# A change to a kernel

A Trainium2 kernel in raw Bass for eight cores. Each change is traced through the code before it is run; then its result is given, and at the end why.

## The reference

~~~python
import jax, jax.numpy as jnp
from jax import lax
import numpy as np
D_MODEL = 2048
BATCH = 4
SEQ = 8192
DEPTH = 1
D_MIX = D_MODEL
D_RET = D_MIX // 2
D_SGU = D_MIX - D_RET
RET_HEADS = 8
RET_HEAD_DIM = D_RET // RET_HEADS
SGU_GROUPS = 8
SGU_GROUP_DIM = D_SGU // SGU_GROUPS
CHUNK = 128
D_FF = 5632
ROPE_BASE = 10000.0
EPS = 1e-6
D_PROJ = 4 * D_RET + 2 * D_SGU
kernel_name = "hybrid_retention_sgu_macaron_layer"
def rmsnorm(x, g):
    xf = x.astype(jnp.float32)
    y = xf * lax.rsqrt(jnp.mean(xf * xf, axis=-1, keepdims=True) + EPS)
    return (y * g.astype(jnp.float32)).astype(x.dtype)
def layernorm_nobias(x, g):
    xf = x.astype(jnp.float32)
    mu = jnp.mean(xf, axis=-1, keepdims=True)
    xc = xf - mu
    y = xc * lax.rsqrt(jnp.mean(xc * xc, axis=-1, keepdims=True) + EPS)
    return (y * g.astype(jnp.float32)).astype(x.dtype)
def swiglu(x, w_gate, w_up, w_down):
    return (jax.nn.silu(x @ w_gate) * (x @ w_up)) @ w_down
def rotary(x, positions):
    half = x.shape[-1] // 2
    inv_freq = ROPE_BASE ** (-jnp.arange(half, dtype=jnp.float32) / half)
    ang = positions.astype(jnp.float32)[..., None] * inv_freq
    cos = jnp.cos(ang)[:, :, None, :]
    sin = jnp.sin(ang)[:, :, None, :]
    xf = x.astype(jnp.float32)
    x1, x2 = xf[..., :half], xf[..., half:]
    return jnp.concatenate([x1 * cos - x2 * sin, x1 * sin + x2 * cos], axis=-1)
def retention_chunkwise(q, k, v):
    b, s, h, d = q.shape
    n = s // CHUNK
    log_gamma = jnp.log1p(-jnp.exp2(-5.0 - jnp.arange(h, dtype=jnp.float32)))
    idx = jnp.arange(CHUNK, dtype=jnp.float32)
    rel = idx[:, None] - idx[None, :]
    causal = rel >= 0
    decay_in = jnp.where(causal[None], jnp.exp(log_gamma[:, None, None] * jnp.where(causal, rel, 0.0)[None]), 0.0)
    xi = jnp.exp(log_gamma[None, :] * (idx + 1.0)[:, None])
    zeta = jnp.exp(log_gamma[None, :] * (CHUNK - 1.0 - idx)[:, None])
    chunk_decay = jnp.exp(log_gamma * CHUNK)
    qc = q.reshape(b, n, CHUNK, h, d)
    kc = k.reshape(b, n, CHUNK, h, d)
    vc = v.reshape(b, n, CHUNK, h, d)
    scores = jnp.einsum('bnchd,bnmhd->bnhcm', qc, kc) * decay_in[None, None]
    inner = jnp.einsum('bnhcm,bnmhe->bnche', scores, vc)
    kv = jnp.einsum('bnmhd,bnmhe->bnhde', kc * zeta[None, None, :, :, None], vc)
    def step(state, kv_n):
        return state * chunk_decay[None, :, None, None] + kv_n, state
    _, prev = lax.scan(step, jnp.zeros((b, h, d, d), jnp.float32), jnp.moveaxis(kv, 1, 0))
    prev = jnp.moveaxis(prev, 0, 1)
    cross = jnp.einsum('bnchd,bnhde->bnche', qc * xi[None, None, :, :, None], prev)
    return (inner + cross).reshape(b, s, h, d)
def spatial_gating(u, v, norm_g, w_s, b_s):
    b, s, _ = u.shape
    n = s // CHUNK
    v = layernorm_nobias(v, norm_g)
    vc = v.reshape(b, n, CHUNK, SGU_GROUPS, SGU_GROUP_DIM)
    mask = jnp.tril(jnp.ones((CHUNK, CHUNK), dtype=bool))
    w = jnp.where(mask[None], w_s, jnp.zeros((), w_s.dtype))
    mixed = jnp.einsum('gts,bnsgc->bntgc', w, vc) + b_s.T[None, None, :, :, None]
    return u * mixed.reshape(b, s, D_SGU)
def setup_inputs(seed: int = 0) -> dict:
    key = jax.random.key(seed)
    ks = jax.random.split(key, 20)
    f32 = jnp.float32
    def normal(k, shape, scale):
        return jax.random.normal(k, shape, f32) * scale
    def gain(k, dim):
        return 1.0 + 0.05 * jax.random.normal(k, (DEPTH, dim), f32)
    x = jax.random.normal(ks[0], (BATCH, SEQ, D_MODEL), f32)
    positions = jnp.broadcast_to(jnp.arange(SEQ, dtype=jnp.int32)[None, :], (BATCH, SEQ))
    return {
        "x": x,
        "positions": positions,
        "ffn1_pre_g": gain(ks[1], D_MODEL),
        "ffn1_w_gate": normal(ks[2], (DEPTH, D_MODEL, D_FF), D_MODEL ** -0.5),
        "ffn1_w_up": normal(ks[3], (DEPTH, D_MODEL, D_FF), D_MODEL ** -0.5),
        "ffn1_w_down": normal(ks[4], (DEPTH, D_FF, D_MODEL), D_FF ** -0.5),
        "ffn1_post_g": gain(ks[5], D_MODEL),
        "mix_pre_g": gain(ks[6], D_MODEL),
        "w_in": normal(ks[7], (DEPTH, D_MODEL, D_PROJ), D_MODEL ** -0.5),
        "ret_norm_g": gain(ks[8], D_RET),
        "sgu_norm_g": gain(ks[9], D_SGU),
        "sgu_w_s": normal(ks[10], (DEPTH, SGU_GROUPS, CHUNK, CHUNK), 0.05),
        "sgu_b_s": 1.0 + 0.1 * jax.random.normal(ks[11], (DEPTH, SGU_GROUPS, CHUNK), f32),
        "w_out": normal(ks[12], (DEPTH, D_MIX, D_MODEL), D_MIX ** -0.5),
        "mix_post_g": gain(ks[13], D_MODEL),
        "ffn2_pre_g": gain(ks[14], D_MODEL),
        "ffn2_w_gate": normal(ks[15], (DEPTH, D_MODEL, D_FF), D_MODEL ** -0.5),
        "ffn2_w_up": normal(ks[16], (DEPTH, D_MODEL, D_FF), D_MODEL ** -0.5),
        "ffn2_w_down": normal(ks[17], (DEPTH, D_FF, D_MODEL), D_FF ** -0.5),
        "ffn2_post_g": gain(ks[18], D_MODEL),
    }
def reference(x, positions, ffn1_pre_g, ffn1_w_gate, ffn1_w_up, ffn1_w_down, ffn1_post_g,
              mix_pre_g, w_in, ret_norm_g, sgu_norm_g, sgu_w_s, sgu_b_s, w_out, mix_post_g,
              ffn2_pre_g, ffn2_w_gate, ffn2_w_up, ffn2_w_down, ffn2_post_g):
    b, s, _ = x.shape
    split_at = [D_RET, 2 * D_RET, 3 * D_RET, 4 * D_RET, 4 * D_RET + D_SGU]
    for l in range(DEPTH):
        h = swiglu(rmsnorm(x, ffn1_pre_g[l]), ffn1_w_gate[l], ffn1_w_up[l], ffn1_w_down[l])
        x = x + 0.5 * rmsnorm(h, ffn1_post_g[l])
        h = rmsnorm(x, mix_pre_g[l])
        z = h @ w_in[l]
        q, k, v, g, u, vs = jnp.split(z, split_at, axis=-1)
        q = q.reshape(b, s, RET_HEADS, RET_HEAD_DIM)
        k = k.reshape(b, s, RET_HEADS, RET_HEAD_DIM)
        v = v.reshape(b, s, RET_HEADS, RET_HEAD_DIM).astype(jnp.float32)
        q = rotary(q, positions) * (RET_HEAD_DIM ** -0.5)
        k = rotary(k, positions)
        ret = retention_chunkwise(q, k, v)
        ret = layernorm_nobias(ret, ret_norm_g[l].reshape(RET_HEADS, RET_HEAD_DIM))
        ret = ret.reshape(b, s, D_RET).astype(x.dtype) * jax.nn.silu(g)
        sgu = spatial_gating(jax.nn.gelu(u), jax.nn.gelu(vs), sgu_norm_g[l], sgu_w_s[l], sgu_b_s[l])
        mix = jnp.concatenate([ret, sgu], axis=-1) @ w_out[l]
        x = x + rmsnorm(mix, mix_post_g[l])
        h = swiglu(rmsnorm(x, ffn2_pre_g[l]), ffn2_w_gate[l], ffn2_w_up[l], ffn2_w_down[l])
        x = x + 0.5 * rmsnorm(h, ffn2_post_g[l])
    return x
~~~

## The kernel

This version passes the check below. Parts that the changes do not touch are left out, as marked.

~~~python
import numpy as np
import ml_dtypes
from contextlib import ExitStack
import concourse.bass as bass
import concourse.mybir as mybir
from concourse.bass_utils import run_bass_kernel_spmd
F32 = mybir.dt.float32
BF16 = mybir.dt.bfloat16
I32 = mybir.dt.int32
AF = mybir.ActivationFunctionType
ALU = mybir.AluOpType
AX = mybir.AxisListType
D = 2048
# ... lines 14 to 24 left out
KB = 1024
# ... lines 26 to 28 left out
class Sched:
# ... lines 30 to 34 left out
    def add(self, eng, fn, reads=(), writes=(), dma_sem=None):
# ... lines 36 to 63 left out
        chan = eng if dma_sem is None else dma_sem
        for r in reads:
            self.rd.setdefault(r, {})[chan] = op.id
        if dma_sem is not None:
# ... lines 68 to 75 left out
    def finalize(self):
        ops = self.ops
        for op in ops:
            real = []
            best = {}
            for d in op.deps:
                p = ops[d]
                if p.dma_sem is None and p.eng == op.eng and op.eng in ("pe", "sp"):
                    continue
                c = p.eng if p.dma_sem is None else p.dma_sem
# ... lines 86 to 93 left out
        for op in ops:
            if op.dma_sem is not None:
# ... lines 96 to 101 left out
        for op in ops:
# ... lines 103 to 108 left out
            for s, v in need.items():
# ... lines 110 to 112 left out
                op.waits.append((s, v))
        self.dma_totals = dcnt
def _consts():
# ... lines 116 to 122 left out
    scale = f(128.0 ** -0.5)
# ... lines 124 to 138 left out
def build(NPG, NMA, NMB):
# ... lines 140 to 179 left out
    G.Q = sb("Q", [128, 68 * 256])
    G.E = sb("E", [128, 24 * 256])
# ... lines 182 to 204 left out
    def emit(sc, engname, e):
        for op in sc.ops:
# ... lines 207 to 211 left out
            if op.sig is not None:
                ins.then_inc(sems[op.sig[0]], 16 if op.dma_sem is not None else 1)
# ... lines 214 to 241 left out
def emit_program(sc, G, CST, seq):
    A = sc.add
# ... lines 244 to 250 left out
    def carve(loc, shape, dt):
        name, off = loc
        t = TEN[name]
        n = int(np.prod(shape[1:]))
        if dt == BF16:
            v = t[:, off // 4: off // 4 + n // 2].bitcast(BF16)
        elif dt == I32:
            v = t[:, off // 4: off // 4 + n].bitcast(I32)
        else:
            v = t[:, off // 4: off // 4 + n]
        if len(shape) == 3:
            v = v.rearrange("p (a b) -> p a b", a=shape[1])
        return v
    def KL(loc, n):
        return K(loc[0], loc[1], n)
    psrr = [0]
    held = set()
# ... lines 268 to 273 left out
    def dma(eng, out, in_, sem, reads=(), writes=()):
        return A(eng, lambda e, o=out, i=in_: e.dma_start(out=o, in_=i), reads=reads, writes=writes, dma_sem=sem)
    bgq = []
    def tick(n=1):
        for _ in range(n):
            while bgq:
                try:
                    next(bgq[0])
                    break
                except StopIteration:
                    bgq.pop(0)
    def bg_drain():
        while bgq:
            tick()
    cl = []
    def cload(out, in_, name):
        dma("sp", out, in_, "const", writes=[(name,)])
        cl.append((name,))
# ... lines 292 to 302 left out
    def sgu_weights():
        for g in range(NH):
            loc = ("P", 68 * KB + (g % 2) * 512)
            wtmp = carve(loc, [128, 128], F32)
            dma("act", wtmp, G.SGU_W[g], "misc%d" % (g % 2), writes=KL(loc, 512))
            b = ps_next()
            A("pe", lambda e, b=b, w=wtmp: e.transpose(out=PS[b][:, 0:128], in_=w, identity=IDF[:]),
              reads=KL(loc, 512) + [("IDF",)], writes=[("ps", b)])
# ... lines 311 to 314 left out
    def seq_gu(f, split):
        for p in list(range(NSP)) * 2 + list(range(NSP, NPR)) if split else range(NPR):
            for m in ("g", "u"):
                for part in ("A", "B"):
                    wq.append((m, f, p, part))
    def seq_down(f):
        for s in range(2):
# ... lines 322 to 329 stand in the diff
        seq_down(0)
        for s in range(2):
            if kind == "p":
                for b in KV_ORDER:
                    wq.append(("in", b, s, "p"))
            else:
                for b in MIX_ORDER:
                    wq.append(("in", b, s, "m"))
                for b in range(8):
                    wq.append(("out", b, s))
# ... lines 340 to 350 left out
    for key in wq:
        bk = base(key)
        if key[0] in ("g", "u"):
            fresh.append(bk not in made)
            if key[3] == "B":
                made.add(bk)
        else:
            fresh.append(bk not in made)
# ... lines 359 to 376 left out
    for i, key in enumerate(wq):
# ... lines 378 to 389 left out
        elif key[0] == "d":
            _, f, cb, fb, _ = key
# ... lines 392 to 442 left out
    def conv_gu(i, key):
# ... lines 444 to 451 left out
        def scale(st, loc, k0, kc):
# ... lines 453 to 468 left out
        for ui in unit_of[i]:
            k0 = unit_of[i].index(ui) * nk
            loc, st = unit_take(ui)
# ... lines 472 to 492 left out
    def conv_down(i, key):
        sl = slot_of[i]
        slv = WSL[sl][:].bitcast(BF16)
        for h, ui in enumerate(unit_of[i]):
            loc, st = unit_take(ui)
            ks = KL(loc, 8 * KB)
            o = slv[:, h * 2048:(h + 1) * 2048]
            si = st.rearrange("p a b -> p (a b)")
# ... lines 501 to 505 left out
        _, f, cb, fb, _ = key
        n = min(8, NFC - fb * 8) * 512
        wstore(G.SD[f][cb][fb][:, 0:n], sl, n, ("d", f, cb, fb))
    def conv_mix(i, key):
# ... lines 510 to 512 left out
        for h, ui in enumerate(unit_of[i]):
            loc, st = unit_take(ui)
            if key[0] == "in":
                for kc in range(4):
# ... lines 517 to 520 left out
                    if kc % 2 == 0:
                        A("act", lambda e, o=o, st=st, kc=kc, c=c: e.activation(out=o, in_=st[:, kc, :], func=AF.Copy,
                                                                               scale=GPRE["mpre"][:, c:c + 1]),
# ... lines 524 to 528 left out
            else:
                o = slv[:, h * 1024:(h + 1) * 1024]
                si = st.rearrange("p a b -> p (a b)")
# ... lines 532 to 554 left out
    def w_issue(i):
# ... lines 556 to 566 left out
        if key[0] in ("g", "u"):
            m, f, p, part = key
# ... lines 569 to 571 left out
        elif key[0] == "d":
            _, f, cb, fb, _ = key
# ... lines 574 to 597 left out
    def col(base_, s, t):
        c = base_ + s * 4 + t
        return ST[:, c:c + 1]
    def load_gs(key):
        dma("act", carve(("E", 16 * KB), [128, D], F32), G.GV[key].partition_broadcast(128), "gs", writes=K("E", 16 * KB, 8 * KB))
    GSv = carve(("E", 16 * KB), [128, D], F32)
    GSK = K("E", 16 * KB, 8 * KB)
    def r1_ops(s, t, nparts, mul):
        c0 = SSP(s, t)
        A("dve", lambda e: e.reduce_sum(out=col(64, s, t), in_=ST[:, c0:c0 + nparts], axis=AX.X),
          reads=[("ssp", s, t)], writes=[("r1", s, t)])
        bias = EPST if mul == 1.0 else EPS4
        A("act", lambda e: e.activation(out=col(64, s, t), in_=col(64, s, t), func=AF.Sqrt, bias=bias[:, 0:1],
                                        scale=1.0 / (D * mul * mul)), reads=[("r1", s, t), ("EPST",), ("EPS4",)], writes=[("r1", s, t)])
        A("dve", lambda e: e.reciprocal(out=col(64, s, t), in_=col(64, s, t)), reads=[("r1", s, t)], writes=[("r1", s, t)])
    def xprime(s, t, hloc, xloc):
        h = carve(hloc, [128, D], F32)
        x = carve(xloc, [128, D], F32)
        A("dve", lambda e: e.scalar_tensor_tensor(out=x, in0=h, scalar=col(64, s, t), in1=x, op0=ALU.mult, op1=ALU.add),
          reads=KL(hloc, 8 * KB) + [("r1", s, t)] + KL(xloc, 8 * KB), writes=KL(xloc, 8 * KB))
    def r2_ops(s, t, xloc, jloc):
        x = carve(xloc, [128, D], F32)
        j = carve(jloc, [128, D], BF16)
        A("act", lambda e: e.activation(out=j, in_=x, func=AF.Square, accum_out=col(72, s, t)),
          reads=KL(xloc, 8 * KB), writes=KL(jloc, 4 * KB) + [("s2", s, t)])
        A("act", lambda e: e.activation(out=col(80, s, t), in_=col(72, s, t), func=AF.Sqrt, bias=EPST[:, 0:1], scale=1.0 / D),
          reads=[("s2", s, t), ("EPST",)], writes=[("r2", s, t)])
        A("dve", lambda e: e.reciprocal(out=col(80, s, t), in_=col(80, s, t)), reads=[("r2", s, t)], writes=[("r2", s, t)])
    def xload(xloc, xsrc):
        src, keys = xsrc
        dma("act", carve(xloc, [128, D], F32), src, "xt_%s_%d" % xloc, reads=keys, writes=KL(xloc, 8 * KB))
    def xstore(xloc, xdst):
        dst, keys = xdst
        dma("act", dst, carve(xloc, [128, D], F32), "xo_%s_%d" % xloc, reads=KL(xloc, 8 * KB), writes=keys)
    evn = [0]
    def evac_copy(out, in_, reads, writes):
        evn[0] += 1
        if evn[0] % 2 == 0:
# ... lines 636 to 645 stand in the diff
        def st2(t):
            hl = hlocf(t)
            xn = (hl[0], hl[1] + 4 * KB)
            r2_ops(s, t, XT[t % 2], xn)
            x = carve(XT[t % 2], [128, D], F32)
            o = carve(xn, [128, D], BF16)
            A("act", lambda e: e.activation(out=o, in_=x, func=AF.Copy, scale=col(80, s, t)),
              reads=KL(XT[t % 2], 8 * KB) + [("r2", s, t)], writes=KL(xn, 4 * KB))
            if xdstf is not None:
                xstore(XT[t % 2], xdstf(t))
        def st3(t):
            hl = hlocf(t)
            xn = (hl[0], hl[1] + 4 * KB)
            xv = carve(xn, [128, D], BF16)
            xl = xntf(t)
            ov = carve(xl, [128, D], BF16)
            for half in range(2):
                b = ps_next()
                pb = PS[b][:].bitcast(BF16)
                for k8 in range(8):
                    kc = half * 8 + k8
                    A("pe", lambda e, pb=pb, k8=k8, kc=kc: e.transpose(out=pb[:, k8 * 128:(k8 + 1) * 128],
# ... lines 668 to 679 stand in the diff
        x = [carve(l, [128, D], F32).rearrange("p (k q c) -> p k q c", q=2, c=128) for l in xlocs]
        b11, b21 = x[0][:, :, 0, :], x[0][:, :, 1, :]
        b12, b22 = x[1][:, :, 0, :], x[1][:, :, 1, :]
        forms = [(b11, b22, ALU.add), (b11, None, None), (b12, b22, ALU.subtract), (b21, b11, ALU.subtract),
                 (b22, None, None), (b11, b12, ALU.add), (b21, b22, ALU.add)]
        xk = KL(xlocs[0], 8 * KB) + KL(xlocs[1], 8 * KB)
        Qs = G.Q[:, s * 8192:s * 8192 + 7168].bitcast(BF16).rearrange("p (m k n) -> p m k n", m=7, k=8)
        bank = {}
        def add(m):
            cl_ = CBL[m % 4]
            o = carve(cl_, [128, 8, 128], BF16)
            f0, f1, op = forms[m]
            if op is None:
                A("act", lambda e: e.activation(out=o, in_=f0, func=AF.Copy), reads=xk, writes=KL(cl_, 2 * KB))
            else:
                A("dve", lambda e: e.tensor_tensor(out=o, in0=f0, in1=f1, op=op), reads=xk, writes=KL(cl_, 2 * KB))
        def tr(m):
            cl_ = CBL[m % 4]
            v = carve(cl_, [128, 8, 128], BF16)
            b = ps_next()
            bank[m] = b
            pb = PS[b][:].bitcast(BF16)
            for k in range(8):
                A("pe", lambda e, k=k, pb=pb: e.transpose(out=pb[:, k * 128:(k + 1) * 128], in_=v[:, k, :], identity=IDB[:]),
                  reads=KL(cl_, 2 * KB) + [("IDB",)], writes=[("ps", b)])
        def ev(m):
            pb = PS[bank[m]][:].bitcast(BF16).rearrange("p (k c) -> p k c", k=8)
            wk = []
            for k in range(8):
                wk += K("Q", s * 32 * KB + ((m * 8 + k) * 256 + q * 128) * 2, 256)
            evac_copy(Qs[:, m, :, q * 128:(q + 1) * 128], pb, [("ps", bank[m])], wk)
        grp = [(0, 1), (2, 3), (4, 5), (6,)]
        for i in range(len(grp) + 2):
            if 0 <= i - 2 < len(grp):
                for m in grp[i - 2]:
                    ev(m)
            if 0 <= i - 1 < len(grp):
                for m in grp[i - 1]:
                    tr(m)
            if i < len(grp):
                for m in grp[i]:
                    add(m)
            yield
    def bnd_pair(s, q, hlocf, xsrcf, xdstf, nparts, mul, XT, junk=("Q", 60 * KB)):
        ts = (2 * q, 2 * q + 1)
        for i, t in enumerate(ts):
            xload(XT[i], xsrcf(t))
        yield
        if hlocf is not None:
            for i, t in enumerate(ts):
                r1_ops(s, t, nparts, mul)
                xprime(s, t, hlocf(t), XT[i])
            yield
        xl = []
        for i, t in enumerate(ts):
            r2_ops(s, t, XT[i], (junk[0], junk[1] + 4 * KB * i))
            dl = XT[i] if hlocf is None else hlocf(t)
            xl.append(dl)
            x = carve(XT[i], [128, D], F32)
            o = carve(dl, [128, D], F32)
            A("act", lambda e, x=x, o=o, t=t: e.activation(out=o, in_=x, func=AF.Copy, scale=col(80, s, t)),
              reads=KL(XT[i], 8 * KB) + [("r2", s, t)], writes=KL(dl, 8 * KB))
            if xdstf is not None:
                xstore(XT[i], xdstf(t))
        yield
        yield from combos(s, xl, q)
    XTE = [("E", 0), ("E", 8 * KB)]
# ... lines 747 to 786 stand in the diff
        def st0(t):
            xload(XT[t % n], xsrcf(t))
        def st1(t):
            r1_ops(s, t, nparts, mul)
            xprime(s, t, hlocf(t), XT[t % n])
        def st2(t):
            xstore(XT[t % n], xdstf(t))
        if n == 1:
            for t in range(4):
                st0(t)
                yield
                st1(t)
                yield
                st2(t)
                yield
            return
        st = [st0, st1, st2]
        for step in range(4 + len(st) - 1):
            for si in reversed(range(len(st))):
                t = step - si
                if 0 <= t < 4:
                    st[si](t)
            yield
    Pb = G.P[:].bitcast(BF16)
    Pact = Pb.rearrange("p (s j n) -> p s j n", s=2, j=NFC)
    QPAIR = G.Q[:, 0:64 * 256].bitcast(BF16).rearrange("p (s n) -> p s n", s=2)
    def gu_half(f, p, m, sub=None):
        N = 512 if sub is None else 256
        subs = (0, 1) if sub is None else (sub,)
        tb = (p % 2) * 12 * KB + (0 if m == "g" else 8 * KB)
        dl, el = ("E", tb), ("E", tb + 2 * KB)
        dT, eT = carve(dl, [128, N], F32), carve(el, [128, N], F32)
        dk, ek = KL(dl, 2 * KB), KL(el, 2 * KB)
        bb = 0 if m == "g" else 4
        sb12, sb21 = ("E", (p % 2) * 12 * KB + 4 * KB), ("E", (p % 2) * 12 * KB + 6 * KB)
# ... lines 822 to 832 left out
        def tt(out, in0, in1, op, reads, writes, eng="dve"):
# ... lines 834 to 836 left out
        for part, mi, mx, bk, st_ in M_ORDER:
# ... lines 838 to 844 left out
            for k in range(8):
                o = (mx * 8 + k) * 256
                A("pe", lambda e, b=b, wv=wv, mi=mi, k=k, o=o, st_=st_: e.matmul(v3(PS[b][:, 0:N]), lhsT=wv[:, mi, k, :], rhs=QPAIR[:, :, o:o + 256] if sub is None else QPAIR[:, sub, o:o + 256],
                                                                               start=(st_ and k == 0), stop=(k == 7), skip_group_check=not st_),
                  reads=K("W%d" % sl, (mi * 8 + k) * 256, 256) + [x for z in subs for x in K("Q", z * 32 * KB + o * 2, 512)], writes=[("ps", b)])
            pk = [("ps", b)]
            pv = PS[b][:, 0:N]
            if (part, mi) == ("A", 0):
                A("act", lambda e, pv=pv: e.activation(out=dT, in_=pv, func=AF.Copy), reads=pk, writes=dk)
            elif (part, mi) == ("A", 1):
                tt(dT, pv, dT, ALU.subtract, pk + dk, dk)
            elif (part, mi) == ("A", 2):
                tt(eT, pv, dT, ALU.add, pk + dk, ek)
            elif (part, mi) == ("A", 3):
                tt(eT, pv, eT, ALU.add, pk + ek, ek)
            elif (part, mi) == ("B", 0):
# ... lines 861 to 866 left out
            elif (part, mi) == ("B", 1):
# ... lines 868 to 878 left out
            else:
                tt(dT, pv, dT, ALU.add, pk + dk, dk)
                if m == "g":
                    sil(dT, dT, dk, dk)
                else:
# ... lines 884 to 898 stand in the diff
            gu_half(f, p, "g")
            tick()
            gu_half(f, p, "u")
            tick()
            if p == 4:
# ... lines 904 to 914 stand in the diff
                sl = w_take(("d", f, cb, fb, s))
                n = min(8, NFC - fb * 8)
                dv = WSL[sl][:, 0:n * 256].bitcast(BF16).rearrange("p (a b) -> p a b", a=n)
                for t in range(4):
                    co = (t % 2) * 256 + (t // 2) * 128
                    for fl in range(n):
                        j = fb * 8 + fl
                        A("pe", lambda e, bk=banks[t], dv=dv, fl=fl, j=j, co=co: e.matmul(
                            PS[bk][:], lhsT=Pact[:, s, j, co:co + 128], rhs=dv[:, fl, :], start=(j == 0), stop=(j == NFC - 1)),
                          reads=K("W%d" % sl, fl * KB, KB) + K("P", s * 44 * KB + j * KB + co * 2, 256), writes=[("ps", banks[t])])
                if fb < 5:
                    tick()
            held.clear()
            for t in range(4):
                bk = banks[t]
                hn, ho = hl(t)
                hv = carve((hn, ho + cb * 2 * KB), [128, 512], F32)
                hk = K(hn, ho + cb * 2 * KB, 2 * KB)
                c = SSP(s, t) + cb
                A("act", lambda e, bk=bk, hv=hv, c=c: e.activation(out=hv, in_=PS[bk][:], func=AF.Square, accum_out=ST[:, c:c + 1]),
                  reads=[("ps", bk)], writes=hk + [("ssp", s, t)])
                A("dve", lambda e, bk=bk, hv=hv, cb=cb: e.tensor_tensor(out=hv, in0=PS[bk][:], in1=GSv[:, cb * 512:(cb + 1) * 512], op=ALU.mult),
                  reads=[("ps", bk)] + GSK, writes=hk)
            tick()
    def rows(g, s, t):
        r = g * TG + s * T + t * 128
        return slice(r, r + 128)
    def src_x(g, s):
        return lambda t: (G.X[rows(g, s, t), :], [])
    def xr(s):
        return lambda t: (G.XR[s * T + t * 128:s * T + (t + 1) * 128, :], [("xr", s, t)])
    COSL, SSGL = ("Q", 28 * KB), ("Q", 30 * KB)
    COS, SSG = carve(COSL, [128, T], F32), carve(SSGL, [128, T], F32)
    CK, SK = KL(COSL, 2 * KB), KL(SSGL, 2 * KB)
    def pos_tables(r0, tl):
# ... lines 950 to 952 left out
        pk, ak, tak, tbk = [KL(l, 2 * KB) for l in locs]
# ... lines 954 to 970 left out
            A("dve", lambda e: e.tensor_tensor(out=TMPA, in0=TMPA, in1=TMPB, op=ALU.add), reads=tak + tbk, writes=tak)
            A("act", lambda e, dst=dst: e.activation(out=dst, in_=TMPA, func=AF.Sin), reads=tak, writes=dk)
        A("dve", lambda e: e.tensor_scalar(out=SSG[0:64, :], in0=SSG[0:64, :], scalar1=-1.0, scalar2=None, op0=ALU.mult),
# ... lines 974 to 979 stand in the diff
            self.kind, self.s, self.g = kind, s, g
            if kind == "m":
                self.QTo, self.KTo, self.KZo, self.Vo = 0, 8 * KB, 16 * KB, 24 * KB
                self.RAB = ("P", 64 * KB)
                self.GINV = ("Q", 52 * KB)
                self.xnt = (lambda t: ("Q", 8 * KB * t)) if s == 0 else (lambda t: ("Q", 32 * KB + 4 * KB * t))
            else:
# ... lines 987 to 989 left out
                self.xnt = hloc_ffn(s)
            n0, o0 = self.xnt(0)
            step = self.xnt(1)[1] - o0
            self.xall = TEN[n0][:, o0 // 4:(o0 + 4 * step) // 4].bitcast(BF16).rearrange("p (t r) -> p t r", t=4)
# ... lines 994 to 1002 left out
        def xk(self, kc, t=None):
            ks = []
            for tt_ in (range(4) if t is None else [t]):
# ... lines 1006 to 1076 left out
        def k_block(self, blk):
            def hk(b, cc, blk=blk):
                h = (blk - 4) * 2 + cc
                self.k_flush()
                self.rotary(b, h, self.KT, K("P", self.KTo + h * KB, KB), self.GINVT, KL(self.GINV, 4 * KB))
                self.kpend.append(h)
            self.proj_fm(blk, hk)
        def v_block(self, blk):
            def hv(b, t):
                c0 = (blk - 8) * 256
                A("act", lambda e, b=b, t=t, c0=c0: e.activation(out=self.V[:, t, c0:c0 + 256], in_=PS[b][:, 0:256], func=AF.Copy),
                  reads=[("ps", b)], writes=K("P", self.Vo + t * 2048 + c0 * 2, 512))
            self.proj_tm(blk, hv)
        def kv_update(self, c, dst):
            for hb in range(2):
                b = ps_next()
                for hh in range(4):
                    h = hb * 4 + hh
# ... lines 1095 to 1097 left out
                for hh in range(4):
                    h = hb * 4 + hh
# ... lines 1100 to 1102 left out
            if dst is not None:
                self.s_cast(dst)
        def s_cast(self, dst):
            o, k = (SBF[:].rearrange("p a b -> p (a b)"), [("SBF", 0)]) if dst == 0 else (
                carve(("P", 86 * KB), [128, 1024], BF16), K("P", 86 * KB, 2 * KB))
            A("act", lambda e: e.activation(out=o, in_=S[:].rearrange("p a b -> p (a b)"), func=AF.Copy),
              reads=[("S",)] + [("S", h) for h in range(NH)], writes=k)
    def cbload(loc, src, sem):
        dma("act", carve(loc, [128, 1024], F32), src.partition_broadcast(128), sem, writes=KL(loc, 4 * KB))
    def prefix_mix(g, s, last):
        wstate["open"] = wstate["taken"] + 8
# ... lines 1114 to 1123 stand in the diff
            tick()
        if last:
            mx.s_cast(0)
    def main_mix(g, s):
        wstate["open"] = wstate["taken"] + 32
        mx = Mix("m", s, g)
        XIL, BSL, SGL = ("Q", 48 * KB), ("Q", 56 * KB), ("P", 84 * KB)
        cbload(SGL, G.G_SGU, "sgain")
        cbload(BSL, G.SGU_B, "bst")
        cbload(mx.GINV, G.C_GINV, "ginv")
# ... lines 1134 to 1137 left out
        pos_tables(g * TG + s * T, mx.RAB)
        XIK, BSK, SGK = KL(XIL, 4 * KB), KL(BSL, 4 * KB), KL(SGL, 4 * KB)
# ... lines 1140 to 1159 left out
        for blk in (20, 21, 22, 23):
# ... lines 1161 to 1166 left out
        for t in range(4):
# ... lines 1168 to 1179 left out
            A("act", lambda e: e.activation(out=sc1(4), in_=sc1(3), func=AF.Sqrt, bias=EPST[:, 0:1], scale=1.0),
# ... lines 1181 to 1188 left out
        for blk in (16, 17, 18, 19):
# ... lines 1190 to 1193 left out
            mx.proj_fm(blk, hu)
        for gi in range(NH):
# ... lines 1196 to 1204 left out
              reads=[("ps", b)] + BSK, writes=SGTK[i])
            A("dve", lambda e, gi=gi, i=i: e.tensor_tensor(out=MIXT[:, 8 + gi, :], in0=SGT[i], in1=UT[:, gi, :], op=ALU.mult),
              reads=SGTK[i] + K("P", 72 * KB + gi * KB, KB), writes=K("P", 40 * KB + gi * KB, KB))
            if gi % 4 == 3:
# ... lines 1209 to 1218 stand in the diff
                h = blk * 2 + cc
                mx.rotary(b, h, QT, K("P", h * KB, KB), XIT, XIK)
            mx.proj_fm(blk, hq)
        QTK = K("P", 0, 8 * KB)
        KTK = K("P", mx.KTo, 8 * KB)
# ... lines 1224 to 1226 left out
        gates = mx.proj_halves((12, 13, 14, 15), hg)
        PTL = [("P", 84 * KB), ("P", 64 * KB)]
        PTT = [carve(l, [128, 2, T], BF16) for l in PTL]
        def scores(c):
            cs = slice(c * 128, (c + 1) * 128)
            pt, pl = PTT[c % 2], PTL[c % 2]
            for hb in range(2):
                b = ps_next()
                for hh in range(4):
                    h = hb * 4 + hh
                    A("pe", lambda e, b=b, hh=hh, h=h: e.matmul(PS[b][:, hh * 128:(hh + 1) * 128], lhsT=mx.KT[:, h, cs], rhs=QT[:, h, cs],
                                                               start=True, stop=True), reads=QTK + KTK, writes=[("ps", b)])
                A("dve", lambda e, b=b, hb=hb: e.tensor_tensor(out=pt[:, hb, :].rearrange("p (a b) -> p a b", a=4),
                                                             in0=PS[b][:].rearrange("p (a b) -> p a b", a=4),
                                                             in1=MASK[:].unsqueeze(1).to_broadcast([128, 4, 128]), op=ALU.mult),
                  reads=[("ps", b), ("MASK",)], writes=K(pl[0], pl[1] + hb * KB, KB))
        def outs(c):
            cs = slice(c * 128, (c + 1) * 128)
            pt, pl = PTT[c % 2], PTL[c % 2]
            sbv, sbk = SBFS[c % 2]
            for hb in range(2):
                b = ps_next()
                for hh in range(4):
                    h = hb * 4 + hh
                    A("pe", lambda e, b=b, hh=hh, h=h, hb=hb: e.matmul(PS[b][:, hh * 128:(hh + 1) * 128], lhsT=pt[:, hb, hh * 128:(hh + 1) * 128],
                                                                    rhs=mx.V[:, c, h * 128:(h + 1) * 128], start=True, stop=False),
                      reads=K(pl[0], pl[1] + hb * KB, KB) + K("P", mx.Vo + c * 2048, 2048), writes=[("ps", b)])
                    A("pe", lambda e, b=b, hh=hh, h=h: e.matmul(PS[b][:, hh * 128:(hh + 1) * 128], lhsT=QT[:, h, cs],
                                                               rhs=sbv[:, h, :], start=False, stop=True),
                      reads=QTK + sbk, writes=[("ps", b)])
                A("act", lambda e, b=b, hb=hb: e.activation(out=RS4[:, c * 8 + hb * 4:c * 8 + (hb + 1) * 4, :].rearrange("p a b -> p (a b)"),
                                                          in_=PS[b][:], func=AF.Copy), reads=[("ps", b)], writes=RSK(c))
                A("act", lambda e, b=b, hb=hb: e.activation(out=RETSQ[:, hb * 4:(hb + 1) * 4, :].rearrange("p a b -> p (a b)"),
# ... lines 1260 to 1268 left out
            A("act", lambda e: e.activation(out=va, in_=va, func=AF.Sqrt, bias=EPST[:, 0:1], scale=1.0), reads=lk + [("EPST",)], writes=lk)
        def normed(c):
            mu, va = [ST[:, o + c * 8:o + 8 + c * 8] for o in (96, 128)]
            lk = [("lnr", c)]
            A("dve", lambda e: e.reciprocal(out=va, in_=va), reads=lk, writes=lk)
            for h in range(NH):
                r = RS4[:, c * 8 + h, :]
# ... lines 1276 to 1294 stand in the diff
        mx.kv_update(0, 1)
        next(gates)
        outs(0)
        mx.kv_update(1, 0)
        next(gates)
        outs(1)
        scores(2)
        mx.kv_update(2, 1)
        normed(0)
        next(gates)
        outs(2)
        scores(3)
        mx.kv_update(3, 0)
# ... lines 1308 to 1320 stand in the diff
            sl = w_take(("out", blk, s))
# ... lines 1322 to 1330 stand in the diff
                                                                      rhs=wv[:, fc, :], start=(fc == 0), stop=(fc == NKC - 1)),
                      reads=K("W%d" % sl, fc * 512, 512) + K("P", 32 * KB + fc * KB, KB), writes=[("ps", b)])
                hl = (hm, hm1)[s](t)
# ... lines 1334 to 1341 left out
            tick()
    first = seq[0][1]
    PXT = [XTE] + [[("P", o * KB), ("P", (o + 8) * KB)] for o in (0, 16, 44)]
    pg = [bnd_pair(i // 2, i % 2, None, src_x(first, i // 2), None, 0, 1.0, PXT[i], ("P", 60 * KB)) for i in range(4)]
    for i in range(4):
        next(pg[i])
    unit_loads(1, units[0]["typ"], 2)
    for step in range(24):
        for i in range(4):
            if step >= 4 * i:
                next(pg[i], None)
    sgu_weights()
    for i, (kind, g) in enumerate(seq):
        nx = seq[i + 1] if i + 1 < len(seq) else None
        gate_up(0, False)
        bg_drain()
        if kind == "p":
            bgq.append(bnd_combo(1, None, src_x(nx[1], 1), None, 0, 1.0))
# ... lines 1360 to 1368 stand in the diff
            prefix_mix(g, 1, nx[0] == "m")
            bg_drain()
# ... lines 1371 to 1385 stand in the diff
                r = (g - base_m) * TG + s * T + t * 128
                return (G.Y[r:r + 128, :], [("y", r)])
            return f_
        if nx is not None:
            bgq.append(bnd_combo(1, None, src_x(nx[1], 1), None, 0, 1.0))
        down(1, 0, "f2post")
        bg_drain()
        bgq.append(bnd_out(0, hloc_ffn(0), xr(0), yd(0), [("E", 0), ("E", 8 * KB)], 4, 0.5))
        if nx is not None:
            bgq.append(bnd_combo(0, None, src_x(nx[1], 0), None, 0, 1.0))
        down(1, 1, "f2post")
        bg_drain()
        bgq.append(bnd_out(1, hloc_ffn(1), xr(1), yd(1), [("Q", 60 * KB)] if nx is not None else [("E", 0), ("E", 8 * KB)], 4, 0.5))
    bg_drain()
    assert wstate["taken"] == len(wq)
def make_in_maps(inputs, NPG, NMA, NMB, B, CST):
# ... lines 1402 to 1406 left out
    shared = {
# ... lines 1408 to 1410 left out
        "g_f1post": f32(inputs["ffn1_post_g"]).reshape(1, D), "g_mpost": f32(inputs["mix_post_g"]).reshape(1, D),
        "g_f2post": f32(inputs["ffn2_post_g"]).reshape(1, D),
# ... lines 1413 to 1443 left out
~~~

## The check

Each version is built for the chip and then run in the instruction-level simulator with its race detector on. The run must end, and the outputs must be finite and agree with the reference within bounds. A version can fail by a data race, a semaphore race, a deadlock, NaN or inf, wrong values, a read of memory that it has not written, or a refusal by the build. The simulator fills memory that was never written with NaN and refuses most reads of bytes that still belong to an earlier tile. The race detector takes semaphore waits and drains, with what follows from them, as order. Queue order serves between TensorE's matmuls and transposes, except in the row-tile case below; on another engine it does not order a compute instruction's write after an earlier compute instruction's read, whatever the distance. It also counts as data races, when nothing orders them, two engines on one PSUM bank and 32-partition quadrant, reads included; two matmuls from different row tiles of one tiling mode into one bank and quadrant; and two Pool instructions in which different Q7 cores both read or both write the same 16 partitions, the cores being counted from each operand's start partition. A wait on an engine's compute instruction covers its earlier compute instructions. Most reads of SBUF or PSUM bytes last written under another tensor's name are refused, padding included.

## Change 1, to the kernel above

~~~diff
--- before.py
+++ after.py
@@ -322,8 +322,8 @@
             for cb in range(4):
                 for fb in range(6):
                     wq.append(("d", f, cb, fb, s))
-    MIX_ORDER = [20, 21, 22, 23, 16, 17, 18, 19, 8, 9, 10, 11, 4, 5, 6, 7, 0, 1, 2, 3, 12, 13, 14, 15]
-    KV_ORDER = [8, 9, 10, 11, 4, 5, 6, 7]
+    MIX_ORDER = [20, 21, 22, 23, 16, 17, 18, 19, 8, 9, 4, 10, 5, 11, 6, 7, 0, 1, 2, 3, 12, 13, 14, 15]
+    KV_ORDER = [8, 9, 4, 10, 5, 11, 6, 7]
     base_m = min(g for k, g in seq if k == "m")
     for kind, g in seq:
         seq_gu(0, False)
@@ -636,10 +636,11 @@
             A("act", lambda e: e.activation(out=out, in_=in_, func=AF.Copy), reads=reads, writes=writes)
         else:
             A("dve", lambda e: e.tensor_copy(out=out, in_=in_), reads=reads, writes=writes)
-    def bnd_plain(s, hlocf, xsrcf, xdstf, xntf, nparts, mul):
+    def bnd_plain(s, hlocf, xsrcf, xdstf, xntf, nparts, mul, loaded=0):
         XT = [("E", 0), ("E", 8 * KB)]
         def st0(t):
-            xload(XT[t % 2], xsrcf(t))
+            if t >= loaded:
+                xload(XT[t % 2], xsrcf(t))
         def st1(t):
             r1_ops(s, t, nparts, mul)
             xprime(s, t, hlocf(t), XT[t % 2])
@@ -668,12 +669,12 @@
                                                                       in_=xv[:, kc * 128:(kc + 1) * 128], identity=IDB[:]),
                       reads=KL(xn, 4 * KB) + [("IDB",)], writes=[("ps", b)])
                 evac_copy(ov[:, half * 1024:(half + 1) * 1024], pb, [("ps", b)], K(xl[0], xl[1] + half * 2048, 2048))
-        st = [st0, st1, st2, None, st3]
-        for step in range(4 + len(st) - 1):
-            for si in reversed(range(len(st))):
-                t = step - si
-                if 0 <= t < 4 and st[si] is not None:
-                    st[si](t)
+        plan = [] if loaded else [(st0, 0), (st0, 1), None]
+        plan += [(st1, 0), (st1, 1), (st2, 0), (st2, 1, st0, 2), (st0, 3), (st3, 0), (st3, 1), (st1, 2), (st1, 3), (st2, 2), (st2, 3), None, None,
+                 (st3, 2), (st3, 3)]
+        for ent in plan:
+            for j in range(0, len(ent or ()), 2):
+                ent[j](ent[j + 1])
             yield
     CBL = [("Q", 60 * KB + i * 2 * KB) for i in range(4)]
     def combos(s, xlocs, q):
@@ -747,40 +748,52 @@
     def bnd_combo(s, hlocf, xsrcf, xdstf, nparts, mul):
         for q in range(2):
             yield from bnd_pair(s, q, hlocf, xsrcf, xdstf, nparts, mul, XTE)
-    def bnd_combo_h(s, hlocf, xsrcf, xdstf, nparts, mul, XT):
+    def bnd_combo_h(s, hlocf, xsrcf, xdstf, nparts, mul, XT, early=2):
         def ld(q):
-            for i in range(2):
-                if xsrcf is not None:
-                    xload(XT[2 * q + i], xsrcf(2 * q + i))
-        def xp(q):
-            for i in range(2):
-                r1_ops(s, 2 * q + i, nparts, mul)
-                xprime(s, 2 * q + i, hlocf(2 * q + i), XT[2 * q + i])
-        def scl(q):
-            for i in range(2):
-                t = 2 * q + i
-                dl = hlocf(t)
-                r2_ops(s, t, XT[t], dl)
-                A("act", lambda e, x=carve(XT[t], [128, D], F32), o=carve(dl, [128, D], F32), t=t: e.activation(out=o, in_=x, func=AF.Copy, scale=col(80, s, t)),
-                  reads=KL(XT[t], 8 * KB) + [("r2", s, t)], writes=KL(dl, 8 * KB))
-                xstore(XT[t], xdstf(t))
-        ld(0)
+            for t in (2 * q, 2 * q + 1):
+                xload(XT[t], xsrcf(t))
+        def xp(t):
+            r1_ops(s, t, nparts, mul)
+            xprime(s, t, hlocf(t), XT[t])
+        def scl(t):
+            dl = hlocf(t)
+            r2_ops(s, t, XT[t], dl)
+            A("act", lambda e, x=carve(XT[t], [128, D], F32), o=carve(dl, [128, D], F32): e.activation(out=o, in_=x, func=AF.Copy, scale=col(80, s, t)),
+              reads=KL(XT[t], 8 * KB) + [("r2", s, t)], writes=KL(dl, 8 * KB))
+            xstore(XT[t], xdstf(t))
+        cg = [combos(s, [hlocf(2 * q), hlocf(2 * q + 1)], q) for q in range(2)]
+        xp(0)
+        xp(1)
         yield
-        xp(0)
         yield
         scl(0)
         yield
-        ld(1)
+        scl(1)
+        yield
+        if early < 4:
+            ld(1)
+        else:
+            xp(2)
+            xp(3)
+        yield
+        next(cg[0])
+        yield
+        next(cg[0])
+        yield
+        if early < 4:
+            xp(2)
+            xp(3)
+        next(cg[0])
+        yield
+        next(cg[0])
+        yield
+        scl(2)
+        next(cg[0])
+        yield
+        scl(3)
+        next(cg[0])
         yield
         yield
-        cg = [combos(s, [hlocf(2 * q), hlocf(2 * q + 1)], q) for q in range(2)]
-        for i in range(6):
-            next(cg[0])
-            if i == 0:
-                xp(1)
-            if i == 3:
-                scl(1)
-            yield
         yield from cg[1]
     def bnd_out(s, hlocf, xsrcf, xdstf, XT, nparts, mul):
         n = len(XT)
@@ -884,15 +897,19 @@
                     o_, ok = aout(0, 0)
                     tt(o_, v3(dT), v3(gdT), ALU.mult, dk + gdk, ok, eng="pool")
             cv_tick()
+            if sub is not None and part + str(mi) in ("A0", "A3", "B1"):
+                held.clear()
+                held.update(range(bb, bb + 4))
+                tick()
+                held.clear()
     def gate_up(f, split):
         wstate["open"] = wstate["taken"] + 4 * NPR
         if split:
-            tick(3)
+            tick()
         for sub, ps in [(0, range(NSP)), (1, range(NSP))] if split else []:
             for p in ps:
                 for m in ("g", "u"):
                     gu_half(f, p, m, sub)
-                    tick(3)
             bg_drain()
         bg_drain()
         for p in range(NSP if split else 0, NPR):
@@ -904,11 +921,15 @@
                 bg_drain()
     def hloc_ffn(s):
         return (lambda t: ("Q", 8 * KB * t)) if s == 0 else (lambda t: ("P", 12 * KB + 8 * KB * t))
-    def down(f, s, post):
+    def down(f, s, post, ahead=None):
         wstate["open"] = wstate["taken"] + 24
         load_gs(post)
         hl = hloc_ffn(s)
         for cb in range(4):
+            if cb == 3 and ahead is not None:
+                bg_drain()
+                for t in range(2):
+                    xload((("E", 0), ("E", 8 * KB))[t], ahead(t))
             banks = [ps_next() for _ in range(4)]
             held.update(banks)
             for fb in range(6):
@@ -974,6 +995,7 @@
           reads=SK, writes=SK)
     hm = lambda t: ("P", 8 * KB * t)
     hm1 = lambda t: ("P", (64, 48, 72, 80)[t] * KB)
+    XTE2 = [("E", 0), ("E", 8 * KB)]
     XTB = [("P", o * KB) for o in (8, 16, 24, 56)]
     class Mix:
         def __init__(self, kind, s, g):
@@ -1114,10 +1136,8 @@
         mx = Mix("p", s, g)
         cbload(mx.GINV, G.C_GINV, "ginv")
         pos_tables(g * TG + s * T, mx.RAB)
-        for blk in (8, 9, 10, 11):
-            mx.v_block(blk)
-        for blk in (4, 5, 6, 7):
-            mx.k_block(blk)
+        for blk in KV_ORDER:
+            (mx.k_block if blk < 8 else mx.v_block)(blk)
         mx.k_flush()
         for c in range(4):
             mx.kv_update(c, None)
@@ -1209,10 +1229,8 @@
                 tick()
         bg_drain()
         load_gs("mpost")
-        for blk in (8, 9, 10, 11):
-            mx.v_block(blk)
-        for blk in (4, 5, 6, 7):
-            mx.k_block(blk)
+        for blk in KV_ORDER:
+            (mx.k_block if blk < 8 else mx.v_block)(blk)
         mx.k_flush()
         for blk in (0, 1, 2, 3):
             def hq(b, cc, blk=blk):
@@ -1276,19 +1294,25 @@
                 A("dve", lambda e, r=r, h=h: e.tensor_scalar(out=r, in0=r, scalar1=mu[:, h:h + 1], scalar2=va[:, h:h + 1],
                                                             op0=ALU.subtract, op1=ALU.mult),
                   reads=lk + K("P", 48 * KB + (c * 8 + h) * 512, 512), writes=K("P", 48 * KB + (c * 8 + h) * 512, 512))
-        def gated(c):
-            cs = slice(c * 128, (c + 1) * 128)
+        tb = {}
+        def turned(c):
             for hb in range(2):
                 b = ps_next()
+                tb[c, hb] = b
                 for hh in range(4):
                     h = hb * 4 + hh
                     A("pe", lambda e, b=b, hh=hh, h=h: e.transpose(out=PS[b][:, hh * 128:(hh + 1) * 128], in_=RS4[:, c * 8 + h, :], identity=IDF[:]),
                       reads=K("P", 48 * KB + (c * 8 + h) * 512, 512) + [("IDF",)], writes=[("ps", b)])
+        def gated(c):
+            cs = slice(c * 128, (c + 1) * 128)
+            for hb in range(2):
+                b = tb[c, hb]
                 for hh in range(4):
                     h = hb * 4 + hh
                     A("dve", lambda e, b=b, hh=hh, h=h: e.scalar_tensor_tensor(out=MIXT[:, h, cs], in0=PS[b][:, hh * 128:(hh + 1) * 128],
                                                                              scalar=RETG[:, h:h + 1], in1=GT[:, h, cs], op0=ALU.mult, op1=ALU.mult),
                       reads=[("ps", b), ("RETG",)] + K("P", 72 * KB + h * KB, KB), writes=K("P", 32 * KB + h * KB, KB))
+        next(gates)
         next(gates)
         scores(0)
         scores(1)
@@ -1308,13 +1332,15 @@
         normed(1)
         next(gates)
         outs(3)
-        next(gates)
         normed(2)
         next(gates)
+        turned(0)
         next(gates)
         next(gates, None)
+        turned(1)
         gated(0)
         normed(3)
+        turned(2)
         gated(1)
         gated(2)
         for blk in range(8):
@@ -1322,9 +1348,10 @@
             wv = WSL[sl][:].bitcast(BF16).rearrange("p (a b) -> p a b", a=16)
             for t in range(4):
                 if blk == 0 and t == 2:
+                    turned(3)
                     gated(3)
-                    for t_ in range(4 if s == 1 else 0):
-                        xload(XTB[t_], xr(1)(t_))
+                    for t_ in range(4 if s == 1 else 2):
+                        xload(XTB[t_] if s == 1 else XTE2[t_], xr(s)(t_))
                 b = ps_next()
                 for fc in range(NKC):
                     A("pe", lambda e, b=b, wv=wv, fc=fc, t=t: e.matmul(PS[b][:, 0:256], lhsT=MIXT[:, fc, t * 128:(t + 1) * 128],
@@ -1360,9 +1387,9 @@
             down(0, 0, "f1post")
             bg_drain()
             bgq.append(bnd_plain(0, hloc_ffn(0), src_x(g, 0), None, hloc_ffn(0), 4, 0.5))
-            down(0, 1, "f1post")
+            down(0, 1, "f1post", src_x(g, 1))
             bg_drain()
-            bgq.append(bnd_plain(1, hloc_ffn(1), src_x(g, 1), None, hloc_ffn(1), 4, 0.5))
+            bgq.append(bnd_plain(1, hloc_ffn(1), src_x(g, 1), None, hloc_ffn(1), 4, 0.5, 2))
             prefix_mix(g, 0, False)
             bg_drain()
             bgq.append(bnd_combo(0, None, src_x(nx[1], 0), None, 0, 1.0))
@@ -1371,15 +1398,15 @@
             continue
         down(0, 0, "f1post")
         bgq.append(bnd_plain(0, hloc_ffn(0), src_x(g, 0), xr(0), hloc_ffn(0), 4, 0.5))
-        down(0, 1, "f1post")
+        down(0, 1, "f1post", src_x(g, 1))
         bg_drain()
-        bgq.append(bnd_plain(1, hloc_ffn(1), src_x(g, 1), xr(1), lambda t: ("Q", 32 * KB + 4 * KB * t), 4, 0.5))
+        bgq.append(bnd_plain(1, hloc_ffn(1), src_x(g, 1), xr(1), lambda t: ("Q", 32 * KB + 4 * KB * t), 4, 0.5, 2))
         main_mix(g, 0)
         bg_drain()
         bgq.append(bnd_combo_h(0, hm, xr(0), xr(0), 8, 1.0, [("E", 0), ("E", 8 * KB)] * 2))
         main_mix(g, 1)
         bg_drain()
-        bgq.append(bnd_combo_h(1, hm1, None, xr(1), 8, 1.0, XTB))
+        bgq.append(bnd_combo_h(1, hm1, None, xr(1), 8, 1.0, XTB, 4))
         gate_up(1, g > base_m)
         def yd(s, g=g):
             def f_(t):
~~~

### Trace

1. Hunks in order.
- `MIX_ORDER`, `KV_ORDER`: weight stream order becomes 8,9,4,10,5,11,6,7.
- `bnd_plain`: new `loaded`, and a `plan` list in place of the step loop; touches E 0-16 KB, the h tiles, the `xntf` tiles and PSUM from `ps_next`.
- `bnd_combo_h`: first loads removed, `early` added, per-tile `xp`/`scl`, two `combos` generators.
- `gu_half`: with `sub`, three ticks inside, with `held` = `bb..bb+3`. `gate_up`: `tick(3)` becomes one first `tick()`, and none after each half.
- `down`: `ahead` drains and loads E 0 and E 8 KB at cb 3.
- `XTE2` is added; `prefix_mix`/`main_mix` loop over `KV_ORDER`; `gated` splits into `turned` and `gated`; gates move; out-phase loads are added for s=0; call sites change.

2. Weight order. `MIX_ORDER` holds 8,9,4,10,5,11,6,7 after 16..19 and before 0..3, and both consumers use `for blk in KV_ORDER`. Blocks below 8 go to `k_block`, the rest to `v_block`. All eight appear once. `k_block` calls `self.k_flush()` before its next rotary, and a final flush follows the loop. In `main_mix` K lies at P 8 KB and V at P 24 KB, so the mixing does not make them overlap there. Closed.

3. `bnd_plain` slots. With `loaded=2`: st1(0), st1(1), st2(0), then `(st2, 1, st0, 2)`. st0(2) reloads E 0 after st2(0) read and stored it; st0(3) reloads E 8 KB after st2(1). st1(2) and st1(3) come later. st3(2) and st3(3) are the last entries. Order within each tile holds.

4. Does the longer plan outlive its h tiles? For s=1, h(3) is P 36-44 KB and its xn is P 40-44 KB, read by st3(3), the 15th trip where the old loop had 8. `main_mix` writes `K("P", 40 * KB + gi * KB, KB)` in the gi loop, before the printed `bg_drain()`. The ticks in the projections ahead of it are left out, so this cannot be counted. A risk remains, not a finding.

5. `ahead`. At cb 3, `bg_drain()` finishes bnd_plain(0), the user of E 0-16 KB, before `xload`. `held` was cleared at the end of cb 2, and `banks` is allocated after the drain. GSv is E 16-24 KB. The loaded generator for s=1 starts next. Closed by `bg_drain()`.

6. `combo_h` loads. For s=0, `main_mix` loads XTE2[0..1] = E 0 and E 8 KB from xr(0); the generator begins with xp(0), xp(1) on those. `ld(1)` reloads them after scl(0), scl(1). For s=1 all four XTB loads are issued in the out phase, and `early=4` skips `ld`. `cg[0]` is advanced 6 times and `combos` yields 4+2=6 times, so no StopIteration escapes. Group 6 is evacuated at i=5. Closed.

7. Gates and `turned`. `turned(c)` stores two banks; `gated(c)` reads them. turned(0), a gate step, turned(1), gated(0), turned(2), gated(1), gated(2): at most four to six banks are live, with the gate step's allocations left out. turned(3) and gated(3) are adjacent. One `next(gates)` moved to the front, so the count is equal. No printed line contradicts it.

8. PSUM in the split `gate_up`. Steps of the s=1 generator, one per tick: 1 xp(0),xp(1); 2 empty; 3 scl(0); 4 scl(1); 5 xp(2),xp(3); 6 cg0 i=0; 7 i=1 (tr of m 0,1); 8 ev, tr 2,3; 9 ev, tr 4,5; 10 ev, tr 6; 11 ev 6; 12 empty; 13 cg1 i=0; 14-17 tr; 18 last ev. Each transpose bank must survive to the next tick, where `ev` reads it.

9. Ticks: one first, then A0, A3, B1 in each half. g p0: 2,3,4. u p0: 5,6,7. g p1: 8,9,10. u p1: 11,12,13. g p2: 14,15,16. u p2: 17,18. NSP is left out; 19 ticks for 18 steps fit NSP=3.

10. Do transposes cross into a half that owns their bank? During g, `held.update(range(bb, bb + 4))` holds 0-3, so the background takes 4-7. At the B1 tick of g, step 10 transposes m=6 into a bank of 4-7. The next tick is A0 of u, and `tick()` stands after A0's product. That product is a matmul into u's banks, `bb = 4`, from `PS[b][:, 0:N]`. `held.clear()` protects only during the tick; it does not make the fixed-bank matmul avoid a bank awaiting `ev`.

11. Which banks? `ps_next` is left out; taking a round robin that skips held banks: step 8 (0-3 held) takes 4,5, step 9 takes 6,7, step 10 wraps to 4. In cg1, step 14 takes 5,6, step 15 takes 7,4, step 16 takes 5,6, and step 16 is again the B1 tick before u p2. So A0 of u damages an unread transpose if its `bk` is 0 (step 10), or 1 or 2 (step 16). Only `bk` 3 escapes both. Step 7's pair in 0-3 is likewise exposed to A0 of g p1. M_ORDER's `bk` is left out.

12. What would the damage be? The tracker orders by `("ps", b)`, so there is no race: the matmul simply precedes `ev` in program order. `ev` reads the bank through `.bitcast(BF16)`. A0 wrote 256 fp32 values per partition there; the low halves read as bf16 are nearly arbitrary 16-bit patterns, and about one in 256 has exponent all ones. Those go into Q as operands of later products, so NaN or inf follows rather than a mild error. The path runs only where `g > base_m`.

13. Does the Trainium skill guard this? Its PSUM page says a `first_mm` matmul overwrites, and the chip does not guard such sharing. The passing version also crossed halves after its steps 9 and 15, so its safety rested on where the round robin stood; the new holds and tick places move the crossings.

14. Weighing. The strongest fault is the transpose bank left unread across the g-to-u boundary (steps 10-11), deterministic but dependent on `bk` and `ps_next`, which are left out. The second is the 15-trip `bnd_plain` against P 40 KB, which would give wrong values. The forecast is a failure by NaN or inf from PSUM bits read as bf16, with a substantial chance that hidden bank numbers avoid it.

Verdict before the run: it produces NaN or inf (chance of passing: 42 in 100).

### Result

The version produced NaN or inf.

~~~text
NonfiniteError: PS4 has 126 nan elements, 0.09613037109375%
~~~

## Trying a fix

Steps 10 to 12 found it. PS4 is `bb = 4` with, likely, `bk` 0; 126 NaN at 0.0961 % means 131072 elements, 128 by 1024 bf16. The 256-wide A0 product's low halves alone predict about 127. The tick must precede A0's product.

~~~diff
--- before.py
+++ after.py
@@ -848,4 +848,9 @@
         def sil(out, in_, reads, writes):
             A("act", lambda e: e.activation(out=out, in_=in_, func=AF.Silu), reads=reads, writes=writes)
+        if sub is not None:
+            held.clear()
+            held.update(range(bb, bb + 4))
+            tick()
+            held.clear()
         for part, mi, mx, bk, st_ in M_ORDER:
             if part + str(mi) in ("A0", "B0"):
@@ -898,5 +903,5 @@
                     tt(o_, v3(dT), v3(gdT), ALU.mult, dk + gdk, ok, eng="pool")
             cv_tick()
-            if sub is not None and part + str(mi) in ("A0", "A3", "B1"):
+            if sub is not None and part + str(mi) in ("A3", "B1"):
                 held.clear()
                 held.update(range(bb, bb + 4))
~~~

Every transpose left pending by a half's B1 tick is evacuated by the next half's opening tick, before that half writes its four banks. New transposes in that tick go to the other four banks, whose earlier products are already read. Three ticks per half remain, so the step count is unchanged. The risk is a fault that the NaN hid: the longer `bnd_plain` against P 40 KB, or banks kept between `turned` and `gated`, which rest on left-out lines. Chance of passing: 85 in 100.

The patched version passed the check.

The run confirms that opening each half with the tick removes the NaN; the patched version was not run on a chip. It cures the fault and keeps three ticks per half, giving up only the tick between A0 and A3. It relies on the left-out `ps_next` skipping `held`, and `bk` 0 was a guess. "The tick must precede A0's product" is too strong: calling `ev` in the step that runs `tr` would also do, in `combos`.

## Why change 1 failed

The deciding rule comes from the code: data left in a bank must be read, in program order, before another user's matmul overwrites it. Dependencies keyed by `("ps", b)` order the overwrite without preventing it, and a hold that ends with the tick reserves nothing after it. Before the change only the round robin's position likely protected these lines. The PSUM page says a first matmul overwrites, so a chip would compute wrong data too (not run).

The trace in hindsight. The forecast was right, by the right cause; steps 10 to 12 decided it. The tick table recounts correctly: 18 generator steps, with step 10 at g's B1 and the next tick after u's A0. In step 7, two `next` calls, `next(gates)` and `next(gates, None)`, stand between `turned(0)` and `turned(1)`. Bank numbers, `bk`, `M_ORDER` and NSP were left out, so step 11 and "NSP=3" rested on a guess; the bank in the message agrees with step 11's for step 10. Step 4's doubt about the 15-trip plan is settled for this check: the patched version keeps that plan and passes.

To carry over. When background work is ticked inside code that uses fixed PSUM banks, follow each bank from its fill to its read and check that no other matmul into that bank runs between the two; a hold that ends with the tick covers allocation, not the wait for the read.
